# A change to a kernel

A Trainium2 kernel in Tile for eight cores. Each change is traced through the code before it is run; then its result is given, and at the end why.

## The inputs

From the reference program:

~~~python
D_MODEL = 1024
BATCH = 1
SEQ = 512
DEPTH = 1
HEAD_DIM = 64
H_FOX = 8
H_DSA = 8
W_FOX = H_FOX * HEAD_DIM
W_DSA = H_DSA * HEAD_DIM
MIX_WIDTH = W_FOX + W_DSA
H_IDX = 8
D_IDX = 64
TOPK_MAX = 256
Q_BLOCK = 128
EPS = 1e-6
IN_WIDTHS = (
    W_FOX, W_FOX, W_FOX,
    H_FOX,
    W_FOX,
    W_DSA, W_DSA, W_DSA,
    H_IDX * D_IDX,
    D_IDX,
    H_IDX,
    W_DSA,
)
N_IN = sum(IN_WIDTHS)
IN_SPLITS = tuple(int(v) for v in np.cumsum(IN_WIDTHS)[:-1])
kernel_name = "hybrid_fox_dsa_adaln_block"
_drawn_inputs = setup_float32
def setup_float32(seed: int = 0) -> dict:
    key = jax.random.key(0)
    ks = jax.random.split(key, 10)
    f32 = jnp.float32
    x = jax.random.normal(ks[0], (BATCH, SEQ, D_MODEL), f32)
    c = jax.random.normal(ks[1], (BATCH, D_MODEL), f32)
    w_mod = jax.random.normal(ks[2], (DEPTH, D_MODEL, 3 * D_MODEL), f32) * (0.5 * D_MODEL ** -0.5)
    b_mod = jax.random.normal(ks[3], (DEPTH, 3 * D_MODEL), f32) * 0.02
    norm_gain = 1.0 + 0.05 * jax.random.normal(ks[4], (DEPTH, D_MODEL), f32)
    w_in = jax.random.normal(ks[5], (DEPTH, D_MODEL, N_IN), f32) * (D_MODEL ** -0.5)
    b_forget = jax.random.normal(ks[6], (DEPTH, H_FOX), f32) * 0.1
    w_out = jax.random.normal(ks[7], (DEPTH, MIX_WIDTH, D_MODEL), f32) * (MIX_WIDTH ** -0.5)
    final_gain = 1.0 + 0.05 * jax.random.normal(ks[8], (D_MODEL,), f32)
    return {"x": x, "c": c, "w_mod": w_mod, "b_mod": b_mod, "norm_gain": norm_gain,
            "w_in": w_in, "b_forget": b_forget, "w_out": w_out, "final_gain": final_gain}
def setup_float32(seed=0):
    import zlib
    import numpy as np
    out = dict(_drawn_inputs(seed))
    spreads = {}
    factors = {'b_mod': 3.366, 'norm_gain': 2.771, 'b_forget': 8.0}
    for name, (base, spread) in spreads.items():
        noise = np.random.default_rng([zlib.crc32(name.encode()), seed]).standard_normal(out[name].shape)
        drawn = base * np.exp(spread * noise) if base else spread * noise
        out[name] = __import__('jax').numpy.asarray(drawn.astype(out[name].dtype))
    for name, factor in factors.items():
        out[name] = (out[name] * factor).astype(out[name].dtype)
    return out
def setup_inputs():
    return {k: jnp.asarray(v).astype(jnp.bfloat16) for k, v in setup_float32(0).items()}
~~~

## The kernel

This version passes the check below.

~~~python
from contextlib import ExitStack
import numpy as np
import ml_dtypes
import concourse.bass as bass
from concourse import mybir
from concourse.libnrt import PhysicalAddress, get_dma_mask_from_physical, logical_to_physical_core_id
from concourse.masks import make_identity
bf = mybir.dt.bfloat16
f32 = mybir.dt.float32
AF = mybir.ActivationFunctionType
OP = mybir.AluOpType
AX = mybir.AxisListType
EIGHT = ("core_a", "core_b", "hbm")
GROUPS = [list(range(8))]
NEG = -1.0e30
FLOOR = -1.0e29
def input_shard_spec():
    return {
        "x": (None, EIGHT, None),
        "w_mod": (None, None, EIGHT),
        "w_out": (None, EIGHT, None),
    }
O_QA, O_KA, O_VA, O_F, O_GA = 0, 512, 1024, 1536, 1544
O_QB, O_KB, O_VB, O_QI, O_KI, O_WI, O_GB = 2056, 2568, 3080, 3592, 4104, 4168, 4176
def _tables():
    p = np.arange(128)
    sel = np.zeros((128, 2, 4, 8, 16), np.float32)
    for lane in p:
        r = lane % 64
        sel[lane, lane // 64, r // 16, :, r % 16] = 1.0
    r = p % 64
    s = 256 * (p // 64)[:, None] + np.arange(256)[None, :]
    mk = np.zeros((128, 8, 256), np.float32)
    for c in range(8):
        t = 128 * (r // 16) + 16 * c + (r % 16)
        mk[:, c] = np.where(s > t[:, None], NEG, 0.0) + -1e-20 * s
    slope = 2.0 ** (-(np.arange(8) + 1.0))
    al = np.zeros((2, 1040 + 4096), np.float32)
    for h in range(8):
        for b in range(4):
            c = 16 + (h * 4 + b) * 32
            al[:, c : c + 16] = 2.0 ** (-(h + 1.0))
    k = np.arange(512)
    al[0, 1040:] = np.tile(256 * (k // 256), 8)
    al[1, 1040:] = np.tile(k % 256, 8)
    return (
        sel.reshape(128, 1024).astype(ml_dtypes.bfloat16),
        mk.reshape(128, 2048),
        al.astype(ml_dtypes.bfloat16),
    )
WARM0, WARM1, WARM2, WARM3, WARM4, WARM5, WARM6 = 5, 2, 4, 3, 0, 2, 6
def kernel(tc, ins, outs):
    nc = tc.nc
    sel_np, mk_np, al_np = _tables()
    d_sel = nc.inline_tensor(sel_np, "t_sel")
    d_mk = nc.inline_tensor(mk_np, "t_mk")
    d_al = nc.inline_tensor(al_np, "t_al")
    out = outs[0][0]
    with tc.tile_pool(name="sb", bufs=1) as sb, tc.tile_pool(
        name="ps", bufs=1, space=bass.MemoryType.PSUM
    ) as ps, tc.manual_schedule(), ExitStack() as stack:
        def psum(name, tag="mm", bufs=2, dtype=f32):
            return ps.tile([128, 512], dtype, tag=tag, bufs=bufs, name=name)
        def crit(name):
            return psum(name, "c", 1)
        def big(name):
            return psum(name, "big", 4)
        def sbt(shape, dtype, name, **kw):
            return sb.tile(list(shape), dtype, name=name, **kw)
        NSEM = 15
        used = iter(range(NSEM))
        def send(dst, src, pat, kind, stream, **kw):
            recv = cc.sems[next(used)]
            inc = cc.remote_dma_broadcast_einops(dst, src, remote_sem=recv, **{kind: pat}, **kw)
            cc.wait_inc(recv, inc, acquire=[dst])
        def exchange(dst, src, stream):
            send(dst, src.rearrange("d (s r) -> d s r", s=8), "H d S r -> S d H r", "rearrange", stream)
        def by_owner(ap):
            return ap.rearrange("d (s b i) -> d b s i", s=8, b=4)
        def nat(ap):
            return ap.rearrange("d (b s i) -> d b s i", s=8, b=4)
        xT = [sbt([128, 8, 256], bf, "xT%d" % h) for h in range(2)]
        xN = sbt([128, 8, 512], bf, "xN")
        modA = sbt([128, 8, 3], f32, "modA")
        ivA = sbt([128, 8, 4], bf, "ivA")
        RfA = sbt([128, 8, 64], f32, "RfA")
        qio = sbt([128, 8, 64], f32, "qio")
        woA = sbt([128, 8, 1024], bf, "woA")
        vbA = sbt([128, 8, 256], bf, "vbA")
        kbA = sbt([66, 8, 512], bf, "kbA")
        qbo = sbt([64, 8, 64], bf, "qbo")
        sgbo = sbt([128, 8, 64], bf, "sgbo")
        yao = sbt([128, 8, 64], bf, "yao")
        oN = sbt([128, 2, 2, 4, 256], bf, "oN")
        shared = [t[:] for t in (*xT, xN, modA, ivA, RfA, qio, woA, vbA, kbA, qbo, sgbo, yao, oN)]
        cc = stack.enter_context(tc.collective(replica_groups=GROUPS, shared_outs=shared, sems=NSEM))
        wi = ins["w_in"][0].rearrange("(k p) n -> p k n", p=128)
        Wq = sbt([128, 8, 136], bf, "Wq")
        Wa = sbt([128, 8, 128], bf, "Wa")
        Wv = sbt([128, 8, 129], bf, "Wv")
        Wb = sbt([128, 8, 256], bf, "Wb")
        xo = sbt([128, 512], bf, "xo")
        stc = sbt([8, 128], bf, "stc")
        st = sbt([32, 128], bf, "st")
        wm = sbt([128, 8, 384], bf, "wm")
        wms = ins["w_mod"][0].rearrange("(k p) n -> p k n", p=128)
        nc.sync.dma_start(out=wm[:, 0:4, :], in_=wms[:, 0:4, :])
        nc.scalar.dma_start(out=stc[:], in_=ins["c"][0].rearrange("(k p) -> k p", p=128))
        nc.sync.dma_start(out=xo[:], in_=ins["x"][0].rearrange("t (f c) -> (t f) c", f=2))
        nc.sync.dma_start(out=wm[:, 4:8, :], in_=wms[:, 4:8, :])
        nc.scalar.dma_start(out=st[0:8, :], in_=ins["norm_gain"][0].rearrange("(k p) -> k p", p=128))
        nc.scalar.dma_start(out=st[8:32, :], in_=ins["b_mod"][0].rearrange("(k p) -> k p", p=128))
        pid = nc.sync.partition_id()
        def load_w(dst, off, n=64):
            nc.sync.dma_start(out=dst, in_=wi[:, :, bass.ds(pid * n + off, n)])
        nc.sync.dma_start(out=Wq[:, :, 64:128], in_=wi[:, :, O_KI : O_KI + 64])
        load_w(Wq[:, :, 0:64], O_QI)
        zz = sbt([128, 512], bf, "zz")
        nc.vector.memset(zz[:], 0.0)
        dum = sbt([1, 4], f32, "dum")
        nc.scalar.activation(dum[:, 0:1], zz[0:1, 0:1], AF.Tanh)
        ident = sbt([128, 128], bf, "ident")
        make_identity(nc, ident[:])
        pidp = nc.gpsimd.partition_id()
        eps = sbt([128, 1], f32, "eps")
        nc.gpsimd.memset(eps[:], 1e-6)
        expo = sbt([128, 2], f32, "expo")
        nc.gpsimd.memset(expo[:, 0:1], -0.5)
        nc.gpsimd.memset(expo[:, 1:2], 0.5)
        i2f = sbt([128, 64], f32, "i2f")
        nc.vector.tensor_tensor(i2f[:], ident[:, 0:64], ident[:, 64:128], OP.add)
        i4 = sbt([128, 32], f32, "i4")
        nc.vector.tensor_reduce(i4[:], ident[:].rearrange("k (c m) -> k m c", c=4), AX.X, OP.add)
        pair = sbt([128, 4, 32], f32, "pair")
        nc.vector.tensor_copy(pair[:], i4[:].unsqueeze(1).broadcast_to([128, 4, 32]))
        c1 = sbt([4, 1], f32, "c1")
        nc.vector.tensor_copy(c1[:], ident[0:4, 2:3])
        c0 = sbt([4, 1], f32, "c0")
        nc.vector.tensor_scalar(c0[:], c1[:], -1.0, 1.0, OP.mult, OP.add)
        tm0 = sbt([128, 512], bf, "tm0")
        nc.gpsimd.memset(tm0[:], 1.0)
        nc.gpsimd.affine_select(
            tm0[:, 0:128], tm0[:, 0:128], pattern=[[1, 128]], compare_op=OP.is_ge, fill=0.0, base=0, channel_multiplier=-1
        )
        causal = sbt([128, 128], bf, "causal")
        nc.gpsimd.memset(causal[:], 0.0)
        nc.gpsimd.affine_select(
            causal[:], causal[:], pattern=[[-1, 128]], compare_op=OP.is_ge, fill=NEG, base=0, channel_multiplier=1
        )
        i2d = sbt([128, 128], f32, "i2d")
        tok = sbt([128, 2, 64], f32, "tok")
        nc.vector.tensor_copy(tok[:, 0, :], ident[:, 0::2])
        nc.vector.tensor_tensor(tok[:, 1, :], ident[:, 0::2], ident[:, 1::2], OP.add)
        nc.vector.tensor_copy(i2d[:].rearrange("k (t a) -> k t a", a=2), tok[:, 1, :].unsqueeze(2).broadcast_to([128, 64, 2]))
        swap = sbt([128, 2, 64], f32, "swap")
        nc.vector.tensor_copy(swap[:, 0, :], ident[:, 64:128])
        nc.vector.tensor_copy(swap[:, 1, :], ident[:, 0:64])
        qz = sbt([66, 16 + 1024], bf, "qz")
        po = [ps.tile([128, 512], f32, tag="o", bufs=1, name="po0")]
        def warm(n, t):
            for _ in range(n):
                nc.tensor.matmul(t[:], zz[:, 0:128], zz[:], start=True, stop=True)
        warm(WARM6, po[0])
        ptc = psum("ptc", dtype=bf)
        nc.tensor.transpose(ptc[:, 0:8], stc[:], ident[0:8, 0:8])
        cT = sbt([128, 8], f32, "cT")
        nc.vector.tensor_copy(cT[:], ptc[:, 0:8])
        th = sbt([128, 8], f32, "th")
        nc.scalar.activation(th[:], cT[:], AF.Tanh, scale=0.5)
        caf = sbt([128, 8], f32, "caf")
        nc.vector.scalar_tensor_tensor(caf[:], th[:], 1.0, cT[:], OP.add, OP.mult)
        ca = sbt([128, 8, 2], bf, "ca")
        nc.vector.tensor_copy(ca[:, :, 0], caf[:])
        nc.vector.tensor_tensor(ca[:, :, 1], caf[:], ca[:, :, 0], OP.subtract)
        pm = psum("pmod")
        def mod_part(k0):
            for k in range(k0, k0 + 4):
                for j in range(3):
                    nc.tensor.matmul(
                        pm[:, 2 * j : 2 * j + 2], wm[:, k, 128 * j : 128 * j + 128], ca[:, k, :],
                        start=k == 0 and j == 0, stop=k == 7 and j == 2,
                    )
        ptr = psum("ptr", dtype=bf)
        for j in range(4):
            nc.tensor.transpose(ptr[:, 128 * j : 128 * j + 128], xo[:, 128 * j : 128 * j + 128], ident[:])
        xto = sbt([128, 8, 64], bf, "xto")
        ptrv = ptr[:].rearrange("p (j t h) -> p h j t", j=4, h=2)
        sq = sbt([128, 512], bf, "sq")
        ssq = sbt([128, 1], f32, "ssq")
        nc.scalar.activation(sq[:], xo[:], AF.Square, accum_out=ssq[:])
        nc.vector.tensor_copy(xto[:, 0:4, :], ptrv[:, 0])
        nc.scalar.copy(xto[:, 4:8, :], ptrv[:, 1])
        warm(1, po[0])
        mod_part(0)
        mod_part(4)
        pss = crit("pss")
        nc.tensor.matmul(pss[:, 0:1], i2d[:], ssq[:], start=True, stop=True)
        mod = sbt([128, 3], f32, "mod")
        nc.vector.tensor_reduce(mod[:], pm[:, 0:6].rearrange("p (j l) -> p j l", l=2), AX.X, OP.add)
        send(modA[:], mod[:], "R p f -> S p R f", "repeat", "m")
        for h in range(2):
            send(xT[h][:], xto[:, 4 * h : 4 * h + 4, :].rearrange("p k t -> p (k t)"), "R p f -> S p R f", "repeat", "x")
        ms = sbt([128, 1], f32, "ms")
        nc.vector.tensor_scalar(ms[:], pss[:, 0:1], 1.0 / 1024, 1e-6, OP.mult, OP.add)
        warm(WARM1, po[0])
        pst = ps.tile([128, 512], bf, tag="big", bufs=4, name="pst")
        nc.tensor.transpose(pst[:, 0:32], st[:], ident[0:32, 0:32])
        stT = sbt([128, 32], f32, "stT")
        nc.vector.tensor_copy(stT[:], pst[:, 0:32])
        opb = sbt([128, 8], f32, "opb")
        nc.vector.tensor_scalar(opb[:], stT[:, 16:24], 1.0, None, OP.add)
        st2 = sbt([128, 2], f32, "st2")
        nc.gpsimd.tensor_tensor(st2[:], ms[:].broadcast_to([128, 2]), expo[:], OP.pow)
        warm(WARM0, po[0])
        Rf = RfA[:].rearrange("p r t -> p (r t)")
        mk = sbt([128, 256], f32, "mk")
        selt = sbt([128, 1024], bf, "selt")
        wo = sbt([128, 1024], bf, "wo")
        fg = sbt([128, 256], bf, "fg")
        bfg = sbt([128, 1], bf, "bfg")
        modc = sbt([128, 24], f32, "modc")
        nc.vector.tensor_scalar(modc[:].rearrange("p (r j) -> p r j", j=3), modA[:], 0.5, None, OP.mult)
        am = sbt([128, 8], f32, "am")
        nc.vector.tensor_tensor(am[:], modc[:, 8:16], opb[:], OP.add)
        nc.vector.tensor_tensor(am[:], am[:], stT[:, 0:8], OP.mult)
        sh = sbt([128, 8], f32, "sh")
        nc.vector.tensor_tensor(sh[:], modc[:, 0:8], stT[:, 8:16], OP.add)
        shl = sbt([128, 8, 4], bf, "shl")
        nc.vector.tensor_copy(shl[:, :, 0:3], sh[:].unsqueeze(2).broadcast_to([128, 8, 3]))
        xn = sbt([128, 512], bf, "xn")
        nc.vector.tensor_scalar(xn[:], xo[:], st2[:, 0:1], None, OP.mult)
        nc.vector.tensor_tensor(shl[:, :, 3], sh[:], shl[:, :, 0], OP.subtract)
        pso = big("pso")
        nc.tensor.matmul(pso[:, 0:64], st2[:, 0:1].broadcast_to([128, 128]), tok[:, 0, :], start=True, stop=True)
        pbi = psum("pbi")
        for kk in range(8):
            nc.tensor.matmul(pbi[0:4, 0:128], shl[:, kk, :], Wq[:, kk, 0:128], start=kk == 0, stop=kk == 7)
        WH = sbt([128, 8, 136], bf, "WH")
        WL = sbt([128, 8, 136], bf, "WL")
        inv4 = sbt([4, 512], bf, "inv4")
        b4 = sbt([4, 136], bf, "b4")
        xR = sbt([128, 8, 512], bf, "xR")
        xTo = sbt([128, 8, 2, 64], bf, "xTo")
        p1 = crit("p1")
        def xk(k):
            return xT[k // 4][:, :, 64 * (k % 4) : 64 * (k % 4) + 64]
        def heads(ap):
            return ap.rearrange("p (r t) -> p r t", r=8)
        def modulate(k, eng):
            src, dst = xN[:, :, 64 * k : 64 * k + 64], heads(xR[:, k, :])
            if eng is nc.scalar:
                eng.activation(dst, src, AF.Identity, scale=am[:, k : k + 1], bias=sh[:, k : k + 1])
            else:
                eng.tensor_scalar(dst, src, am[:, k : k + 1], sh[:, k : k + 1], OP.mult, OP.add)
        bh = sbt([4, 136], bf, "bh")
        bd = sbt([4, 136], f32, "bd")
        bh0 = sbt([4, 136], f32, "bh0")
        def fold(t, c, d):
            nc.vector.tensor_copy(bh[:, c:d], t[0:4, c:d])
            nc.vector.tensor_scalar(bh0[:, c:d], bh[:, c:d], c0[:], None, OP.mult)
            nc.vector.tensor_tensor(bd[:, c:d], t[0:4, c:d], bh[:, c:d], OP.subtract)
            nc.vector.scalar_tensor_tensor(b4[:, c:d], bd[:, c:d], c1[:], bh0[:, c:d], OP.mult, OP.add)
        for k in range(8):
            nc.scalar.activation(WH[:, k, 0:128], Wq[:, k, 0:128], AF.Copy, scale=am[:, k : k + 1])
            nc.vector.scalar_tensor_tensor(
                WL[:, k, 0:128], Wq[:, k, 0:128], am[:, k : k + 1], WH[:, k, 0:128], OP.mult, OP.subtract
            )
            if k == 1:
                sto = sbt([128, 64], f32, "sto")
                nc.vector.tensor_copy(sto[:], pso[:, 0:64])
                ivo = sbt([128, 4], bf, "ivo")
                nc.vector.tensor_copy(ivo[:], st2[:, 1:2].broadcast_to([128, 4]))
                gb16 = sbt([128, 8], bf, "gb16")
                nc.vector.tensor_tensor(ivo[:, 1:2], st2[:, 1:2], ivo[:, 0:1], OP.subtract)
                nc.vector.tensor_tensor(gb16[:], modc[:, 16:24], stT[:, 24:32], OP.add)
                nc.vector.tensor_copy(Wq[0:1, 0, 128:129], sto[0:1, 0:1])
                nc.sync.dma_start(out=Wq[:, :, 128:136], in_=wi[:, :, O_WI : O_WI + 8])
                send(RfA[:], sto[:], "R p t -> S p R t", "repeat", "st")
                send(ivA[:], ivo[:], "R p f -> S p R f", "repeat", "iv")
            if k == 2:
                xnto = sbt([128, 8, 64], bf, "xnto")
                ptnv = ptn[:].rearrange("p (j t h) -> p h j t", j=4, h=2)
                nc.vector.tensor_copy(xnto[:, 0:4, :], ptnv[:, 0])
            if k == 6:
                nc.scalar.copy(xnto[:, 4:8, :], ptnv[:, 1])
                nc.gpsimd.tensor_copy(xTo[:, :, 1, :], xTo[:, :, 0, :])
                send(xN[:], xnto[:].rearrange("p k t -> p (k t)"), "R p f -> S p R f", "repeat", "xn")
            nc.tensor.matmul(p1[:], WH[:, k, 0:128], xk(k), start=k == 0, stop=False)
            nc.tensor.matmul(p1[:], WL[:, k, 0:128], xk(k), start=False, stop=False)
            if k == 0:
                ptn = psum("ptn", dtype=bf)
                for j in range(4):
                    nc.tensor.transpose(ptn[:, 128 * j : 128 * j + 128], xn[:, 128 * j : 128 * j + 128], ident[:])
                for h in range(2):
                    xTf = xT[h][:].rearrange("p r f -> p (r f)").rearrange("p (b e k q i) -> p e q b k i", b=4, e=2, k=4, q=4)
                    nc.gpsimd.tensor_copy(
                        xTo[:, 4 * h : 4 * h + 4, 0, :].rearrange("p k (b i) -> p b k i", i=16),
                        xTf[:, bass.ds(pidp // 4, 1), bass.ds(pidp % 4, 1)].rearrange("p e q b k i -> p (e q b) k i"),
                    )
            if k == 5:
                pinv = psum("pinv")
                for r in range(8):
                    nc.tensor.matmul(
                        pinv[0:4, 64 * r : 64 * r + 64], ivA[:, r, :], ident[:, 0::2], start=True, stop=True
                    )
        nc.scalar.copy(inv4[:], pinv[0:4, :])
        fold(pbi, 0, 128)
        nc.tensor.matmul(p1[:], b4[:, 0:128], inv4[:], start=False, stop=True)
        pbw = psum("pbw")
        for kk in range(8):
            nc.tensor.matmul(pbw[0:4, 128:136], shl[:, kk, :], Wq[:, kk, 128:136], start=kk == 0, stop=kk == 7)
        aw = sbt([128, 8, 8], f32, "aw")
        nc.vector.tensor_tensor(aw[:], Wq[:, :, 128:136], am[:].unsqueeze(2).broadcast_to([128, 8, 8]), OP.mult)
        nc.vector.tensor_copy(WH[:, :, 128:136], aw[:])
        nc.vector.tensor_tensor(WL[:, :, 128:136], aw[:], WH[:, :, 128:136], OP.subtract)
        invo = sbt([4, 2, 64], bf, "invo")
        for a in range(2):
            nc.gpsimd.tensor_copy(
                invo[:, a].rearrange("o (b i) -> o b i", i=16),
                inv4[:].rearrange("o (b s i) -> o s b i", s=8, i=16)[:, bass.ds(pidp, 1)].rearrange("o s b i -> o (s b) i"),
            )
        qi = sbt([64, 512], f32, "qi")
        nc.scalar.copy(by_owner(qi[:]), nat(p1[0:64, :]))
        exchange(qio[64:128], qi[:], "qi")
        nc.scalar.copy(mk[0:1, 0:1], qi[0:1, 0:1])
        ki = sbt([128, 512], f32, "ki")
        nc.vector.tensor_tensor(ki[64:128, :], p1[64:128, :], Rf[64:128, :], OP.mult)
        fold(pbw, 128, 136)
        nc.scalar.copy(ki[0:64, :], ki[64:128, :])
        gr = []
        for h in range(2):
            pg = crit("pg") if h else big("pg")
            for j in range(4):
                nc.tensor.matmul(
                    pg[:, 128 * j : 128 * j + 128], gb16[:, 4 * h + j : 4 * h + j + 1].broadcast_to([128, 128]), ident[:],
                    start=True, stop=True,
                )
            gr.append(sbt([128, 512], bf, "gr", bufs=2))
            nc.scalar.copy(gr[h][:], pg[:])
        pw = psum("pw")
        for k in range(8):
            lhs = xTo[:, k].rearrange("p a t -> p (a t)")
            nc.tensor.matmul(pw[:, 0:8], lhs, WH[:, k, 128:136], start=k == 0, stop=False)
            nc.tensor.matmul(pw[:, 0:8], lhs, WL[:, k, 128:136], start=False, stop=False)
        nc.tensor.matmul(pw[:, 0:8], invo[:].rearrange("o a t -> o (a t)"), b4[:, 128:136], start=False, stop=True)
        nc.vector.tensor_copy(qio[0:64, 0:4, :], qio[64:128, 0:4, :])
        wown = sbt([128, 4], f32, "wown")
        for e in range(2):
            nc.vector.tensor_copy(wown[64 * e : 64 * e + 64], pw[64 * e : 64 * e + 64, e:8:2])
        modulate(0, nc.gpsimd)
        modulate(2, nc.scalar)
        modulate(3, nc.vector)
        Wd = sbt([128, 4, 64], f32, "Wd")
        for p_ in (2, 0, 3, 1):
            nc.gpsimd.tensor_scalar(Wd[:, p_, :], i2f[:], wown[:, p_ : p_ + 1], None, OP.mult)
        nc.sync.dma_start(out=mk[:], in_=d_mk[:, bass.ds(pid * 256, 256)])
        load_w(Wv[:, :, 0:64], O_VA)
        load_w(Wv[:, :, 64:128], O_VB)
        load_w(Wv[:, :, 128:129], O_F, n=1)
        nc.sync.dma_start(out=bfg[:], in_=ins["b_forget"][:, bass.ds(pid, 1)].broadcast_to([128, 1]))
        load_w(Wa[:, :, 0:64], O_QA)
        load_w(Wa[:, :, 64:128], O_KA)
        nc.sync.dma_start(out=wo[:], in_=ins["w_out"][0])
        for i, o in enumerate([O_QB, O_KB, O_GA, O_GB]):
            load_w(Wb[:, :, 64 * i : 64 * i + 64], o)
        nc.sync.dma_start(out=selt[:], in_=d_sel[:, :])
        nc.sync.dma_start(out=qz[64:66, :], in_=d_al[:, 0:1040])
        nc.sync.dma_start(out=kbA[64:66].rearrange("e h t -> e (h t)"), in_=d_al[:, 1040:5136])
        for q in range(4):
            nc.sync.dma_start(
                out=fg[32 * q : 32 * q + 32, :],
                in_=ins["final_gain"][None, 256 * q : 256 * q + 256].broadcast_to([32, 256]),
            )
        modulate(1, nc.gpsimd)
        rel = sbt([128, 4, 512], f32, "rel")
        tiles = {}
        order = (2, 0, 3, 1)
        for p_ in order:
            t = tiles[p_] = big("sc")
            u = slice(64 * (p_ // 2), 64 * (p_ // 2) + 64)
            nc.tensor.matmul(
                t[:], qio[u, 2 * p_ : 2 * p_ + 2, :].rearrange("d h r -> d (h r)"), ki[u, :], start=True, stop=True
            )
        psc = crit("psc")
        for i, p_ in enumerate(order):
            if i % 2:
                nc.scalar.activation(rel[:, p_, :], tiles[p_][:], AF.Relu)
            else:
                nc.vector.tensor_scalar(rel[:, p_, :], tiles[p_][:], 0.0, None, OP.max)
            if i == 0:
                modulate(4, nc.vector)
                modulate(5, nc.vector)
            if i == 2:
                modulate(6, nc.vector)
                modulate(7, nc.vector)
            for f in range(2):
                nc.tensor.matmul(
                    psc[64 * f : 64 * f + 64, 0:256], Wd[:, p_, :], rel[:, p_, 256 * f : 256 * f + 256],
                    start=i == 0, stop=i == 3,
                )
        nc.vector.memset(qz[0:64], 0.0)
        woS = sbt([128, 1024], bf, "woS")
        for h in range(2):
            nc.gpsimd.tensor_tensor(woS[:, 512 * h : 512 * h + 512], gr[h][:], wo[:, 512 * h : 512 * h + 512], OP.mult)
        mb0 = sbt([128, 128], bf, "mb0")
        nc.vector.tensor_scalar(mb0[:], mk[:, 0:128], FLOOR, NEG, OP.is_lt, OP.mult)
        sc = sbt([128, 256], f32, "sc")
        nc.vector.tensor_tensor(sc[:], psc[:, 0:256], mk[:], OP.add)
        vals = sbt([128, 128], f32, "vals")
        wk = sbt([128, 256], f32, "wk")
        state = dict(cur=sc, i=0)
        def rounds(n, fill=()):
            fill = list(fill)
            for _ in range(n):
                i = state["i"]
                nc.vector.max(vals[:, 8 * i : 8 * i + 8], state["cur"][:])
                if fill:
                    fill.pop(0)()
                if i < 15:
                    nc.vector.match_replace(wk[:], vals[:, 8 * i : 8 * i + 8], state["cur"][:], 2 * NEG)
                    state["cur"] = wk
                    if fill:
                        fill.pop(0)()
                state["i"] = i + 1
            assert not fill
        def proj(w, name):
            t = psum(name)
            for k in range(8):
                nc.tensor.matmul(t[:], w[:, k, :], xR[:, k, :], start=k == 0, stop=k == 7)
            return t
        va = sbt([128, 4, 64], bf, "va")
        vb = sbt([128, 4, 64], bf, "vb")
        pv = [psum("pv") for _ in range(2)]
        for t4 in range(4):
            o = 129 * (t4 % 2)
            for k in range(8):
                nc.tensor.matmul(
                    pv[t4 // 2][:, o : o + 129], xR[:, k, 128 * t4 : 128 * t4 + 128], Wv[:, k, :],
                    start=k == 0, stop=k == 7,
                )
        z = sbt([128, 4], f32, "z")
        for h in range(2):
            pvh = pv[h][:, 0:258].rearrange("p (a d) -> p a d", a=2)
            nc.scalar.activation(
                z[:, 2 * h : 2 * h + 2], pvh[:, :, 128], AF.Identity, bias=bfg[:]
            )
            nc.scalar.copy(va[:, 2 * h : 2 * h + 2], pvh[:, :, 0:64])
            nc.scalar.copy(vb[:, 2 * h : 2 * h + 2], pvh[:, :, 64:128])
        az = sbt([128, 4], f32, "az")
        nc.scalar.activation(az[:], z[:], AF.Abs)
        nc.scalar.activation(az[:], az[:], AF.Exp, scale=-1.0)
        nc.scalar.activation(az[:], az[:], AF.Ln, bias=1.0)
        rz = sbt([128, 4], f32, "rz")
        nc.scalar.activation(rz[:], z[:], AF.Relu, scale=-1.0)
        nlf = sbt([128, 4], f32, "nlf")
        nc.gpsimd.tensor_tensor(nlf[:], az[:], rz[:], OP.add)
        nlb = sbt([128, 2, 4], bf, "nlb")
        nc.gpsimd.tensor_copy(nlb[:, 0, :], nlf[:])
        nc.gpsimd.tensor_tensor(nlb[:, 1, :], nlf[:], nlb[:, 0, :], OP.subtract)
        nc.scalar.activation(dum[:, 1:2], zz[0:1, 0:1], AF.Exp)
        send(vbA[:], vb[:].rearrange("p a d -> p (a d)"), "R p f -> S p R f", "repeat", "vb")
        p2 = proj(Wa, "p2")
        qa = sbt([64, 512], bf, "qa")
        ka = sbt([64, 512], bf, "ka")
        nc.scalar.copy(ka[:], p2[64:128, :])
        nc.scalar.mul(qa[:], p2[0:64, :], 0.125)
        p3 = proj(Wb[:, :, 0:128], "p3")
        qb = sbt([64, 512], bf, "qb")
        nc.scalar.mul(by_owner(qb[:]), nat(p3[0:64, :]), 0.125)
        exchange(qbo[:], qb[:], "qb")
        kb = sbt([128, 512], bf, "kb")
        nc.scalar.copy(kb[64:128], p3[64:128, :])
        send(kbA[0:64], kb[64:128], "R p f -> S p R f", "repeat", "kb")
        send(woA[:], woS[:], "R p f -> S p R f", "repeat", "wo")
        pcu = crit("pcu")
        for i in range(4):
            n = 512 - 128 * i
            for e in range(2):
                nc.tensor.matmul(
                    pcu[:, 128 * i : 512], nlb[:, e, i : i + 1].broadcast_to([128, 128]), tm0[:, 0:n],
                    start=i == 0 and e == 0, stop=i == 3 and e == 1,
                )
        bcu = sbt([128, 512], f32, "bcu")
        nc.scalar.copy(bcu[:], pcu[:])
        fs = []
        for b in range(4):
            n = 128 * (b + 1)
            t = big("fs")
            nc.tensor.matmul(t[:, 0:n], qa[:, 128 * b : 128 * b + 128], ka[:, 0:n], start=True, stop=False)
            nc.tensor.matmul(t[:, n - 128 : n], ident[:], causal[:], start=False, stop=True)
            fs.append(t)
        ptA = sbt([128, 4, 512], bf, "ptA")
        fx = {}
        def fox1(b):
            n = 128 * (b + 1)
            lg = sbt([128, 512], f32, "lg", bufs=4)
            nm = sbt([128, 1], f32, "nm", bufs=4)
            nc.vector.tensor_tensor_reduce(lg[:, 0:n], fs[b][:, 0:n], bcu[:, 0:n], 1.0, NEG, OP.add, OP.max, nm[:])
            nmn = sbt([128, 1], f32, "nmn", bufs=4)
            nc.scalar.mul(nmn[:], nm[:], -1.0)
            pb = sbt([128, 512], bf, "pb", bufs=4)
            rs = sbt([128, 1], f32, "rs", bufs=4)
            nc.scalar.activation(pb[:, 0:n], lg[:, 0:n], AF.Exp, bias=nmn[:], accum_out=rs[:])
            fx[b] = pb, rs
        def fox2(b):
            pb, rs = fx[b]
            rc = sbt([128, 1], f32, "rc", bufs=4)
            nc.vector.reciprocal(rc[:], rs[:])
            dg = sbt([128, 128], bf, "dg", bufs=4)
            if b < 2:
                nc.gpsimd.tensor_scalar(dg[:], ident[:], rc[:], None, OP.mult)
            else:
                nc.scalar.activation(dg[:], ident[:], AF.Copy, scale=rc[:])
            fx[b] = pb, dg
        def fox3(b):
            n = 128 * (b + 1)
            pb, dg = fx[b]
            pt = crit("pt") if b % 2 else psum("pt")
            for j in range(b + 1):
                nc.tensor.matmul(
                    pt[:, 128 * j : 128 * j + 128], pb[:, 128 * j : 128 * j + 128], dg[:], start=True, stop=True
                )
            nc.scalar.copy(ptA[:, 0 : b + 1, 128 * b : 128 * b + 128], pt[:, 0:n].rearrange("p (j q) -> p j q", q=128))
        nc.gpsimd.tensor_copy(
            qz[0:64, 16:1040].rearrange("d (hb i) -> d hb i", i=32)[:, :, 0:16],
            qbo[:].rearrange("d h (b i) -> d (h b) i", i=16),
        )
        rounds(8)
        rounds(1, [lambda: fox1(0), lambda: fox1(1)])
        rounds(1, [lambda: fox1(2), lambda: fox1(3)])
        p4 = psum("p4")
        def p4_part(k0):
            for k in range(k0, k0 + 4):
                nc.tensor.matmul(p4[:], Wb[:, k, 128:256], xR[:, k, :], start=k == 0, stop=k == 7)
        p4_part(0)
        dl, dx = [], {}
        ptB = sbt([128, 4, 8, 4, 16], bf, "ptB")
        def dsa_mask(b, m_):
            n = 128 * (b + 1)
            t = dl[b]
            s0, s1 = selt[:, 128 * b : 128 * b + 128], selt[:, 512 + 128 * b : 640 + 128 * b]
            m = min(n, 256)
            nc.tensor.matmul(t[:, 0:m], s0, m_[:, 0:m], start=False, stop=n <= 256)
            if n > 256:
                nc.tensor.matmul(t[:, 256:n], s1, m_[:, 0 : n - 256], start=False, stop=True)
        for b in range(4):
            n = 128 * (b + 1)
            t = big("dl")
            for e in range(2):
                for p_ in range(4):
                    h = 2 * p_ + e
                    q0 = 16 + (h * 4 + b) * 32 - 16 * e
                    nc.tensor.matmul(
                        t[32 * p_ : 32 * p_ + 32, 0:n], qz[:, q0 : q0 + 32], kbA[:, h, 0:n],
                        start=e == 0, stop=False, tile_position=(0, 32 * p_),
                    )
            dl.append(t)
            if b == 0:
                dsa_mask(0, mb0)
        p4_part(4)
        rounds(1, [lambda: fox2(0), lambda: fox2(1)])
        rounds(1, [lambda: fox2(2), lambda: fox2(3)])
        g2 = sbt([128, 512], f32, "g2")
        g1 = sbt([128, 512], f32, "g1")
        sg = sbt([128, 512], bf, "sg")
        for b in range(4):
            fox3(b)
            if b == 2:
                nc.scalar.activation(g1[:], g1[:], AF.Copy, bias=1.0)
            if b == 1:
                nc.scalar.mul(by_owner(g2[:]), nat(p4[:]), 0.5)
                nc.scalar.activation(by_owner(g1[:]), nat(p4[:]), AF.Tanh, scale=0.5)
        warm(WARM2, po[0])
        nc.gpsimd.tensor_tensor(sg[:], g1[:], g2[:], OP.mult)
        exchange(sgbo[0:64], sg[64:128], "gb")
        def dsa_exp(b):
            n = 128 * (b + 1)
            t = dl[b]
            nm = sbt([128, 1], f32, "nmB", bufs=4)
            nc.vector.tensor_reduce(nm[:], t[:, 0:n], AX.X, OP.max, negate=True)
            pb = sbt([128, 512], bf, "pbB", bufs=4)
            rs = sbt([128, 1], f32, "rsB", bufs=4)
            nc.scalar.activation(pb[:, 0:n], t[:, 0:n], AF.Exp, bias=nm[:], accum_out=rs[:])
            dx[b] = pb, rs
        def dsa_diag(b, eng=nc.vector):
            pb, rs = dx[b]
            rc = sbt([128, 1], f32, "rcB", bufs=4)
            nc.vector.reciprocal(rc[:], rs[:])
            dg = sbt([128, 128], bf, "dgB", bufs=4)
            if eng is nc.scalar:
                eng.activation(dg[:], ident[:], AF.Copy, scale=rc[:])
            else:
                eng.tensor_scalar(dg[:], ident[:], rc[:], None, OP.mult)
            dx[b] = pb, dg
        def dsa_t(b, j0=0, j1=None):
            pb, dg = dx[b]
            pt = big("ptb") if j0 else psum("ptb")
            for j in range(j0, j1 or b + 1):
                nc.tensor.matmul(
                    pt[:, 128 * j : 128 * j + 128], pb[:, 128 * j : 128 * j + 128], dg[:], start=True, stop=True
                )
            return pt
        def dsa_put(b, pt, j0, j1, act):
            dst = ptB[:, j0:j1, :, b, :]
            src = pt[:, 128 * j0 : 128 * j1].rearrange("p (j h i) -> p j h i", h=8, i=16)
            if act:
                nc.scalar.copy(dst, src)
            else:
                nc.vector.tensor_copy(dst, src)
        def out_proj(g, y, w0, last):
            for p_ in range(4):
                for h in range(4):
                    nc.tensor.matmul(
                        po[g][32 * h : 32 * h + 32, 0:256], y(p_), woA[:, w0 + p_, 256 * h : 256 * h + 256],
                        start=False, stop=last and p_ == 3, tile_position=(0, 32 * h),
                    )
        rounds(13 - state["i"])
        rounds(1, [lambda: dsa_exp(0)])
        rounds(1)
        swp = swap[:].rearrange("p a b -> p (a b)")
        psw, psx = psum("psw"), psum("psx")
        nc.tensor.matmul(psw[:, 8:128], swp, vals[:, 0:120][:, ::-1], start=True, stop=True)
        def residual(g):
            for k in range(2):
                for h in range(4):
                    nc.tensor.matmul(
                        po[g][32 * h : 32 * h + 32, 128 * k : 128 * k + 128],
                        xTo[:, 2 * h + k, 0, 32 * g : 32 * g + 32], ident[:],
                        start=k == 0, stop=False, tile_position=(0, 32 * h),
                    )
        residual(0)
        rounds(1)
        nc.tensor.matmul(psx[:, 0:8], swp, vals[:, 120:128][:, ::-1], start=True, stop=True)
        pya = crit("pya")
        for j in range(4):
            nc.tensor.matmul(
                pya[0:64, 128 * j : 512], va[:, j, :], ptA[:, j, 128 * j : 512], start=j == 0, stop=j == 3
            )
        mg = sbt([128, 128], f32, "mg")
        nc.vector.scalar_tensor_tensor(mg[:, 8:128], vals[:, 8:128], FLOOR, psw[:, 8:128], OP.max, OP.max)
        nc.vector.scalar_tensor_tensor(mg[:, 0:8], vals[:, 0:8], FLOOR, psx[:, 0:8], OP.max, OP.max)
        thr = sbt([128, 1], f32, "thr")
        nc.vector.tensor_reduce(thr[:], mg[:], AX.X, OP.min)
        dsa_diag(0, nc.scalar)
        mb = sbt([128, 256], bf, "mb")
        nc.vector.tensor_scalar(mb[:], sc[:], thr[:], NEG, OP.is_lt, OP.mult)
        ya = sbt([64, 512], bf, "ya")
        yc = sbt([64, 512], f32, "yc")
        nc.scalar.copy(by_owner(yc[:]), nat(pya[0:64, :]))
        nc.gpsimd.tensor_tensor(ya[:], yc[:], sg[0:64], OP.mult)
        exchange(yao[0:64], ya[:], "ya")
        nc.gpsimd.tensor_copy(sgbo[64:128, 0::2, :], sgbo[0:64, 1::2, :])
        nc.gpsimd.tensor_copy(yao[64:128, 0::2, :], yao[0:64, 1::2, :])
        for b in (1, 3, 2):
            dsa_mask(b, mb)
        pt0 = dsa_t(0)
        po.append(crit("po1"))
        residual(1)
        warm(WARM3, psum("pwm"))
        def attend(g):
            py = big("py")
            for p_ in range(4):
                for e in range(2):
                    h = 2 * p_ + e
                    nj = 2 * g + 2
                    for j in range(nj):
                        b0 = max(j, 2 * g)
                        nc.tensor.matmul(
                            py[64 * e : 64 * e + 64, 32 * p_ + 16 * (b0 - 2 * g) : 32 * p_ + 32],
                            vbA[:, h, 64 * j : 64 * j + 64],
                            ptB[:, j, h, b0 : 2 * g + 2, :].rearrange("p b i -> p (b i)"),
                            start=j == 0, stop=j == nj - 1,
                        )
            yb = sbt([128, 4, 32], bf, "yb", bufs=2)
            nc.vector.tensor_tensor(
                yb[:], py[:, 0:128].rearrange("p (a r) -> p a r", a=4), sgbo[:, 0::2, 32 * g : 32 * g + 32], OP.mult
            )
            return yb
        fin = {}
        def finish_a(g):
            sq2 = sbt([128, 256], bf, "sq2", bufs=2)
            ssq2 = sbt([128, 1], f32, "ssq2", bufs=2)
            nc.scalar.activation(sq2[:], po[g][:, 0:256], AF.Square, accum_out=ssq2[:])
            pss2 = psum("pss2")
            nc.tensor.matmul(pss2[:, 0:1], pair[:].rearrange("k a r -> k (a r)"), ssq2[:], start=True, stop=True)
            fin[g] = pss2
        def finish_b(g):
            rms = sbt([128, 1], f32, "rms", bufs=2)
            nc.scalar.activation(rms[:], fin[g][:, 0:1], AF.Sqrt, scale=1.0 / 1024, bias=eps[:])
            rstd2 = sbt([128, 1], f32, "rstd2", bufs=2)
            nc.vector.reciprocal(rstd2[:], rms[:])
            on = sbt([128, 256], bf, "on", bufs=2)
            nc.vector.scalar_tensor_tensor(on[:], po[g][:, 0:256], rstd2[:], fg[:], OP.mult, OP.mult)
            fin[g] = on
        osem = {g: cc.sems[next(used)] for g in (0, 1)}
        def to_rank0(g):
            engines = [mybir.EngineType.Pool]
            if g:
                engines.append(mybir.EngineType.SP)
            for arm in tc.SwitchCoreId(engines):
                rank = arm.logical % 8
                phys = [logical_to_physical_core_id(arm.logical - rank + r, arm.node_id_4) for r in range(8)]
                to = PhysicalAddress.from_phys(phys[0], node_id=arm.node_id_4)
                mask = [get_dma_mask_from_physical(p, phys[0]) for p in phys]
                pieces = []
                for h in range(4):
                    for b in range(2):
                        p = 32 * h + 16 * b
                        dst = bass.Dst(oN[16 * rank : 16 * rank + 16, g, b, h, :], rid=to.rid, pnc=to.pnc, write_sem=osem[g].sem)
                        pieces.append(([fin[g][p : p + 16, :]], [dst]))
                cc.remote_dma_fused([bass.RemoteDMATransfer(dma_engine_mask=mask[rank], pieces=pieces)])
                if rank == 0 and g:
                    for w in range(2):
                        cc.wait_inc(osem[w], sum(m.bit_count() for m in mask), acquire=[oN[:, w]])
                        for b in range(2):
                            r0 = 256 * w + 128 * b
                            nc.sync.dma_start(out=out[r0 : r0 + 128, :], in_=oN[:, w, b].rearrange("p h f -> p (h f)"))
        dsa_exp(1)
        dsa_put(0, pt0, 0, 1, True)
        dsa_exp(3)
        dsa_exp(2)
        dsa_diag(1)
        dsa_diag(3)
        pt1 = dsa_t(1)
        warm(WARM4, big("pwm"))
        dsa_put(1, pt1, 0, 2, True)
        pt3 = dsa_t(3, 0, 2), dsa_t(3, 2, 4)
        dsa_diag(2)
        dsa_put(3, pt3[0], 0, 2, True)
        nc.scalar.activation(dum[:, 2:3], zz[0:1, 0:1], AF.Sqrt)
        dsa_put(3, pt3[1], 2, 4, False)
        pt2 = dsa_t(2)
        out_proj(0, lambda p_: yao[:, 2 * p_, 0:32], 0, False)
        dsa_put(2, pt2, 0, 3, False)
        yb0 = attend(0)
        out_proj(1, lambda p_: yao[:, 2 * p_, 32:64], 0, False)
        out_proj(0, lambda p_: yb0[:, p_, :], 4, True)
        yb1 = attend(1)
        finish_a(0)
        out_proj(1, lambda p_: yb1[:, p_, :], 4, True)
        finish_b(0)
        to_rank0(0)
        finish_a(1)
        finish_b(1)
        to_rank0(1)
~~~

## The check

Each version is built for the chip and then run in the instruction-level simulator with its race detector on. The run must end, and the outputs must be finite and agree with the reference within bounds. A version can fail by a data race, a semaphore race, a deadlock, NaN or inf, wrong values, a read of memory that it has not written, or a refusal by the build. The simulator fills memory that was never written with NaN and refuses most reads of bytes that still belong to an earlier tile. Tile gives a tile its slot at its first write; tiles of one tag take their slots in the order in which the code first writes them, while other ready work may be reordered; a deadlock over slots is found when the kernel is built.

## Change 1, to the kernel above

~~~diff
--- before.py
+++ after.py
@@ -482,26 +482,41 @@
                 )
         bcu = sbt([128, 512], f32, "bcu")
         nc.scalar.copy(bcu[:], pcu[:])
-        fs = []
-        for b in range(4):
+        fs = {}
+        for b in (0, 3, 1, 2):
             n = 128 * (b + 1)
             t = big("fs")
             nc.tensor.matmul(t[:, 0:n], qa[:, 128 * b : 128 * b + 128], ka[:, 0:n], start=True, stop=False)
             nc.tensor.matmul(t[:, n - 128 : n], ident[:], causal[:], start=False, stop=True)
-            fs.append(t)
+            fs[b] = t
         ptA = sbt([128, 4, 512], bf, "ptA")
         fx = {}
-        def fox1(b):
+        lgs = [sbt([128, 512], f32, "lg", bufs=4) for _ in range(4)]
+        nms = [sbt([128, 4], f32, "nm", bufs=4) for _ in range(4)]
+        def fox1(b, j):
+            c = slice(128 * j, 128 * j + 128)
+            nc.vector.tensor_tensor_reduce(
+                lgs[b][:, c], fs[b][:, c], bcu[:, c], 1.0, NEG, OP.add, OP.max, nms[b][:, j : j + 1]
+            )
+        def fox_exp(b, src):
             n = 128 * (b + 1)
-            lg = sbt([128, 512], f32, "lg", bufs=4)
-            nm = sbt([128, 1], f32, "nm", bufs=4)
-            nc.vector.tensor_tensor_reduce(lg[:, 0:n], fs[b][:, 0:n], bcu[:, 0:n], 1.0, NEG, OP.add, OP.max, nm[:])
             nmn = sbt([128, 1], f32, "nmn", bufs=4)
-            nc.scalar.mul(nmn[:], nm[:], -1.0)
+            nc.vector.tensor_reduce(nmn[:], src, AX.X, OP.max, negate=True)
             pb = sbt([128, 512], bf, "pb", bufs=4)
             rs = sbt([128, 1], f32, "rs", bufs=4)
-            nc.scalar.activation(pb[:, 0:n], lg[:, 0:n], AF.Exp, bias=nmn[:], accum_out=rs[:])
+            nc.scalar.activation(pb[:, 0:n], lgs[b][:, 0:n], AF.Exp, bias=nmn[:], accum_out=rs[:])
             fx[b] = pb, rs
+        nc.gpsimd.tensor_copy(
+            qz[0:64, 16:1040].rearrange("d (hb i) -> d hb i", i=32)[:, :, 0:16],
+            qbo[:].rearrange("d h (b i) -> d (h b) i", i=16),
+        )
+        lc = sbt([128, 512], f32, "lc")
+        nc.scalar.copy(lc[:], fs[3][:])
+        nc.gpsimd.tensor_tensor(lgs[3][:], lc[:], bcu[:], OP.add)
+        tree = sbt([128, 256 + 128 + 64], f32, "tree")
+        nc.gpsimd.tensor_tensor(tree[:, 0:256], lgs[3][:, 0:256], lgs[3][:, 256:512], OP.max)
+        nc.gpsimd.tensor_tensor(tree[:, 256:384], tree[:, 0:128], tree[:, 128:256], OP.max)
+        nc.gpsimd.tensor_tensor(tree[:, 384:448], tree[:, 256:320], tree[:, 320:384], OP.max)
         def fox2(b):
             pb, rs = fx[b]
             rc = sbt([128, 1], f32, "rc", bufs=4)
@@ -521,13 +536,10 @@
                     pt[:, 128 * j : 128 * j + 128], pb[:, 128 * j : 128 * j + 128], dg[:], start=True, stop=True
                 )
             nc.scalar.copy(ptA[:, 0 : b + 1, 128 * b : 128 * b + 128], pt[:, 0:n].rearrange("p (j q) -> p j q", q=128))
-        nc.gpsimd.tensor_copy(
-            qz[0:64, 16:1040].rearrange("d (hb i) -> d hb i", i=32)[:, :, 0:16],
-            qbo[:].rearrange("d h (b i) -> d (h b) i", i=16),
-        )
         rounds(8)
-        rounds(1, [lambda: fox1(0), lambda: fox1(1)])
-        rounds(1, [lambda: fox1(2), lambda: fox1(3)])
+        rounds(1, [lambda: (fox1(0, 0), fox_exp(0, nms[0][:, 0:1])), lambda: fox1(1, 0)])
+        rounds(1, [lambda: (fox1(1, 1), fox_exp(1, nms[1][:, 0:2])), lambda: fox1(2, 0)])
+        rounds(1, [lambda: fox1(2, 1), lambda: (fox1(2, 2), fox_exp(2, nms[2][:, 0:3]))])
         p4 = psum("p4")
         def p4_part(k0):
             for k in range(k0, k0 + 4):
@@ -558,7 +570,7 @@
             if b == 0:
                 dsa_mask(0, mb0)
         p4_part(4)
-        rounds(1, [lambda: fox2(0), lambda: fox2(1)])
+        rounds(1, [lambda: (fox2(0), fox2(1)), lambda: fox_exp(3, tree[:, 384:448])])
         rounds(1, [lambda: fox2(2), lambda: fox2(3)])
         g2 = sbt([128, 512], f32, "g2")
         g1 = sbt([128, 512], f32, "g1")
@@ -730,13 +742,13 @@
         nc.scalar.activation(dum[:, 2:3], zz[0:1, 0:1], AF.Sqrt)
         dsa_put(3, pt3[1], 2, 4, False)
         pt2 = dsa_t(2)
-        out_proj(0, lambda p_: yao[:, 2 * p_, 0:32], 0, False)
         dsa_put(2, pt2, 0, 3, False)
         yb0 = attend(0)
-        out_proj(1, lambda p_: yao[:, 2 * p_, 32:64], 0, False)
+        out_proj(0, lambda p_: yao[:, 2 * p_, 0:32], 0, False)
         out_proj(0, lambda p_: yb0[:, p_, :], 4, True)
         yb1 = attend(1)
         finish_a(0)
+        out_proj(1, lambda p_: yao[:, 2 * p_, 32:64], 0, False)
         out_proj(1, lambda p_: yb1[:, p_, :], 4, True)
         finish_b(0)
         to_rank0(0)
~~~

### Trace

1. The diff in order.
 - The `fs` loop runs b in (0, 3, 1, 2) and fills a dict; tag "big", 4 banks.
 - `lgs` and `nms` are made up front (tags "lg" and "nm", bufs=4), with `nms` widened to [128, 4].
 - `fox1(b, j)` works on one 128-column chunk; `fox_exp(b, src)` takes the negated max and the exp.
 - The `qz` copy moves up. New `lc` [128, 512] and `tree` [128, 448] in f32 serve block 3 through ScalarE and GpSimd.
 - Three rounds calls carry the chunks instead of two; `fox_exp(3, ...)` goes into the next one.
 - At the tail, `out_proj(0, yao)` goes after `attend(0)` and `out_proj(1, yao)` after `finish_a(0)`.

2. Slots of "big". The four `sc` tiles are read by the `rel` instructions, all written earlier in the code, so `fs[0]`, `fs[3]`, `fs[1]`, `fs[2]` take four banks. The next users are `dl[0]` to `dl[3]`. Can a `dl` wait for a reader that comes after it? The readers of `fs[0]` are `fox1(0, 0)`; of `fs[3]` only `nc.scalar.copy(lc[:], fs[3][:])`; of `fs[1]` chunks 0 and 1; of `fs[2]` chunks 0, 1 and 2. Every one stands before `p4 = psum("p4")` and thus before the `dl` loop. No reader depends on a `dl` tile. The slot cycle does not arise.

3. Chunk coverage. b=0 has n=128 and chunk 0. b=1 has n=256: chunk 0 in round 9's second fill, chunk 1 in round 10's first. b=2 has n=384: chunk 0 in round 10's second fill, chunks 1 and 2 in round 11. The sources are `nms[0][:, 0:1]`, `nms[1][:, 0:2]` and `nms[2][:, 0:3]`, so every column read has been written. Column 3 of these tiles and all of `nms[3]` are neither written nor read. The exp reads `lgs[b][:, 0:n]`, exactly the written columns. Each reduction starts from NEG, and the max of chunk maxima equals the whole-row max; `negate=True` replaces the earlier multiply by -1. The values match the old ones.

4. Block 3. `fs[3]` has n=512, and both its matmuls precede the ScalarE copy to `lc`. GpSimd cannot access PSUM by the Trainium skill's PSUM page; here its operands are `lc`, `bcu`, `lgs[3]` and `tree`, all SBUF. The tree runs 0:256 from the two 256 halves, 256:384 from 0:128 and 128:256, then 384:448 from 256:320 and 320:384. Width is 256+128+64 = 448, so the last column fits. `fox_exp(3, tree[:, 384:448])` reduces 64 maxima covering all 512 columns. Does a Pool instruction read what a different core wrote? Each keeps the same partitions, and Q7 core k serves the same 16 partitions of each; Tile also tracks the dependence. Masked entries are near -1e30, finite in fp32, and exp gives 0.

5. Same-engine hazards on VectorE. The skill's VectorE page warns that a [P, 1] statistic read by the next instruction without a semaphore is stale. `fox1(0, 0)` writes `nms[0][:, 0:1]` and `fox_exp` reads it at once. Both are pool tiles inside Tile with no `tile_critical`, so the read-after-write is recorded and gets its wait. The same covers `nmn`, written by VectorE and read by ScalarE as `bias`. `fs` in PSUM and `bcu` in SBUF give one PSUM tensor input, starting at partition 0 like the rest.

6. Round counts. Fills pop after `max` and after `match_replace`. The calls are 8, 1, 1, 1, so i reaches 11; then 1 and 1 give 13. `rounds(13 - state["i"])` becomes rounds(0), which has no fill and passes `assert not fill`. Then 1, 1, and 1 give 16, filling `vals[:, 0:128]`. At `psw`, i is 15, so `vals[:, 0:120]` is written. Every two-fill call has i < 15, so both fills are popped. The total is unchanged.

7. Keys of `fx`. `fox_exp(0)` to `fox_exp(2)` run before round 12, where `fox2(0)` and `fox2(1)` come in one fill. `fox_exp(3)` is the second fill there, and `fox2(2)`, `fox2(3)` follow in round 13. `fox3` comes later. Tags "pb", "rs", "nmn" have four buffers for four tiles each. "lg" is first written by `lgs[3]`, then 0, 1, 2; four slots, no reuse.

8. Cross-engine waits. VectorE at `fox_exp(3)` waits for Pool; Pool waits on the `qz` copy, which needs `qbo` from peers, then on `lc`; ScalarE's copy needs PE's `fs[3]`, built from `qa`, `ka`. Peers send `qb` after `p3`, none of it behind the `fox_exp(3)` result. `qz[0:64]` was zeroed before the copy, and no `qz` access lies between its old and new position. No cycle closes.

9. Space. Added bytes per partition are 2048 for `lc`, 1792 for `tree`, and under 0.5 KiB for `nms`. The listed tiles come to about 180 KB against about 208 KiB usable, a gap much wider than 5 KiB.

10. Tail on `po[0]`. `residual(0)` opens each quadrant with `start=k == 0` on columns 0:128, and columns 128:256 overwrite cleared bits. Both `out_proj(0, ...)` calls use start=False, and nothing else writes that bank in between: `attend(0)` goes to a "big" bank. `finish_a(0)` still reads after `out_proj(0, ..., 4, True)`.

11. Tail on `po[1]`. `residual(1)` opens it; `out_proj(1, yao)` now follows `finish_a(0)`, whose matmul targets `pss2` in an "mm" bank. "c" has no later tile after `po1`. `pss2` needs an "mm" bank freed by `dsa_put(3, pt3[0], ...)`, issued long before. `yao[64:128, 0::2]` was filled by Pool before either call. `finish_a(1)` stays after both contributions. Only the order of summation against the other core work changes, not the terms.

12. Weighing. No fault has been found. The riskiest new access is GpSimd's and VectorE's reading of block 3 through `lc`, `lgs[3]` and `tree`; it is closed by `nc.scalar.copy(lc[:], fs[3][:])` preceding them and by the 448-column width. A small doubt remains over the tile `nms[3]` that no instruction touches, and the skill does not say how such a tile is treated. The forecast is a pass.

Verdict before the run: it passes the check (chance of passing: 90 in 100).

### Result

The version was refused by the build.

~~~text
AssertionError: tensor_tensor on nc.gpsimd: max with in0 dt.float32, in1 dt.float32 and out dt.float32 has no Pool-engine datapath: with a floating-point out the Pool engine runs only pow, or add, subtract and mult on floating-point inputs (neuron-cc: NCC_IBIR766 "the Pool engine only supports pow/add/subtract/mult for float TensorTensor", or NCC_IXCG966 / NCC_IXCG083 when in0 is a 32- or 64-bit integer); use nc.vector.tensor_tensor
~~~

## Trying a fix

The message refuses a tensor_tensor on nc.gpsimd with max whose two inputs and output are float32. With a floating-point output, a tensor_tensor on Pool runs only pow, or add, subtract and mult on floating-point inputs. The change adds three such calls: the lines that write tree[:, 0:256], tree[:, 256:384] and tree[:, 384:448], all from f32 tiles. The message stops at one call and does not name which; by code order it is the first, and the other two would meet the same rule. Step 4 checked memory and widths, not the operator. The Pool add into lgs[3] is allowed, and so are the other printed Pool tensor_tensor calls. The repair must supply block 3's row maximum on an engine that has max. fox_exp already runs a VectorE max tensor_reduce, so it can reduce all 512 columns of lgs[3] directly, without tree.

~~~diff
--- before.py
+++ after.py
@@ -514,8 +514,4 @@
         nc.scalar.copy(lc[:], fs[3][:])
         nc.gpsimd.tensor_tensor(lgs[3][:], lc[:], bcu[:], OP.add)
-        tree = sbt([128, 256 + 128 + 64], f32, "tree")
-        nc.gpsimd.tensor_tensor(tree[:, 0:256], lgs[3][:, 0:256], lgs[3][:, 256:512], OP.max)
-        nc.gpsimd.tensor_tensor(tree[:, 256:384], tree[:, 0:128], tree[:, 128:256], OP.max)
-        nc.gpsimd.tensor_tensor(tree[:, 384:448], tree[:, 256:320], tree[:, 320:384], OP.max)
         def fox2(b):
             pb, rs = fx[b]
@@ -571,5 +567,5 @@
                 dsa_mask(0, mb0)
         p4_part(4)
-        rounds(1, [lambda: (fox2(0), fox2(1)), lambda: fox_exp(3, tree[:, 384:448])])
+        rounds(1, [lambda: (fox2(0), fox2(1)), lambda: fox_exp(3, lgs[3][:])])
         rounds(1, [lambda: fox2(2), lambda: fox2(3)])
         g2 = sbt([128, 512], f32, "g2")
~~~

No Pool max remains, while the ScalarE copy and Pool add of block 3 stay. The reduction reads 512 written columns in SBUF and yields the same negated maximum. Removing tree frees 1792 bytes per partition, and no wait cycle is added: fs[3] is still released by the copy to lc before the dl tiles. The refusal may have hidden a later fault, such as the never-written nms[3] or SBUF space taken by lc, but neither looks likely to fail. Chance of passing: 86 in 100.

The patched version passed the check.

The pass confirms that the build accepts the version without a Pool max and that its outputs agree with the reference within bounds; it was not run on a chip. The patch cures the fault for the check. It keeps the copy to `lc`, the Pool add, the chunks and the tail reorder, but gives up Pool's share of the maximum: VectorE reduces 512 columns instead of 64. Moving the three tree calls to `nc.vector.tensor_tensor` was another place to mend, not run.

## Why change 1 failed

The rule that decides the case is the build's own: it tests the ALU operation together with the dtypes, so operands in SBUF are not enough for Pool. Before the change, block 3's maximum was taken by VectorE inside `tensor_tensor_reduce`, and the kernel's Pool `tensor_tensor` calls used only pow, add, subtract and mult.

On a chip. The build refuses this version, so no program exists and nothing reaches a chip.

The trace in hindsight. Step 4 went wrong. It checked that GpSimd touches no PSUM: "here its operands are `lc`, `bcu`, `lgs[3]` and `tree`, all SBUF". It then checked widths and cores, but not whether Pool can run `OP.max` on f32. In the kernel before the change, max appears only in VectorE calls, such as those for `rel` and `mg`. That pattern is a warning, though not proof.

Step 12 named this very path as the riskiest access and closed it with the copy's order and the 448-column width, neither of which bears on the operation. Its doubt about the untouched `nms[3]` did not come true: the patched version keeps that tile and passed. It also keeps the `fs` order, the moved `qz` copy and the tail reorder of steps 10 and 11, so the run bears these out together, though none was tested alone. No second fault showed.

To carry over. When a change moves elementwise work to Pool, check each call's ALU operation together with its in and out dtypes, besides its memory: a floating-point tensor_tensor there takes pow, add, subtract or mult, but not max.
